# A change to a kernel

A Trainium2 kernel in raw Bass. Each change is traced through the code before it is run; then its result is given, and at the end why.

## The inputs

From the reference program:

~~~python
D_MODEL = 2048
BATCH = 1
SEQ = 256
DEPTH = 2
HEAD_DIM = 128
A_HEADS = 6
A_HALF = HEAD_DIM // 2
A_WIDTH = A_HEADS * HEAD_DIM
B_HEADS = 6
B_WIDTH = B_HEADS * HEAD_DIM
B_Q_RANK = 512
B_KV_RANK = 256
IDX_HEADS = 16
IDX_DIM = 64
TOPK_MAX = 256
C_GROUPS = 4
C_GROUP_DIM = 128
C_WIDTH = C_GROUPS * C_GROUP_DIM
CHUNK = 128
MIX_WIDTH = A_WIDTH + B_WIDTH + C_WIDTH
IN_SIZES = (A_WIDTH, A_WIDTH, A_WIDTH, B_Q_RANK, B_KV_RANK, IDX_DIM, IDX_HEADS, C_WIDTH, C_WIDTH)
IN_COLS = sum(IN_SIZES)
MEM_LEN = 256
X_HEADS = 4
X_DIM = 128
FFN_HIDDEN = ((-(-8 * D_MODEL // 3) + 255) // 256) * 256
REL_BUCKETS = 32
REL_MAX_DIST = 128
REL_HEADS = A_HEADS + B_HEADS
Q_BLOCK = 128
EPS = 1e-6
DEPTH_2 = 1
HEAD_DIM_2 = 64
N_Q_HEADS = D_MODEL // 128
N_KV_HEADS = 4
Q_PER_KV = N_Q_HEADS // N_KV_HEADS
ATTN_W = N_Q_HEADS * HEAD_DIM_2
KV_W = N_KV_HEADS * HEAD_DIM_2
WINDOW = 128
BLOCK = 128
SSM_W = D_MODEL // 2
GROUP = 16
N_GROUPS = SSM_W // GROUP
STATE = 64
NORM_EPS = 1e-6
def setup_inputs(seed=0):
    out = dict(first_inputs(seed))
    for name, value in second_inputs(seed + 1).items():
        if name != "x":
            out[name + "_2"] = value
    return out
def setup_inputs(seed=0):
    import zlib
    import numpy as np
    out = dict(_drawn_inputs(seed))
    spreads = {}
    factors = {'c_ln_g': 2.932,
     'c_ln_b': 6.368,
     'norm_w_2': 8.0,
     'q_norm_w_2': 8.0,
     'k_norm_w_2': 8.0,
     'sinks_2': 8.0,
     'A_re_2': 64.0,
     'A_im_2': 64.0,
     'log_dt_2': 64.0,
     'B_re_2': 64.0,
     'B_im_2': 64.0,
     'C_re_2': 64.0,
     'C_im_2': 64.0,
     'b_glu_2': 53.093}
    for name, (base, spread) in spreads.items():
        noise = np.random.default_rng([zlib.crc32(name.encode()), seed]).standard_normal(out[name].shape)
        drawn = base * np.exp(spread * noise) if base else spread * noise
        out[name] = __import__('jax').numpy.asarray(drawn.astype(out[name].dtype))
    for name, factor in factors.items():
        out[name] = (out[name] * factor).astype(out[name].dtype)
    return out
~~~

## The kernel

This version passes the check below. Parts that the changes do not touch are left out, as marked.

~~~python
import math
from contextlib import ExitStack
import concourse.bass as bass
import numpy as np
from concourse import mybir
F32 = mybir.dt.float32
F32R = mybir.dt.float32r
ALU = mybir.AluOpType
ACT = mybir.ActivationFunctionType
AX = mybir.AxisListType
P = 128
D = 2048
KD = D // P
T = 256
# ... lines 15 to 37 left out
def plan(specs):
    groups, unit = {}, 0
    for n, (name, kchunks, width, form) in enumerate(specs):
# ... lines 41 to 44 left out
NJ = FF // W
START = [(f"mem_{a}{l}", KD, W, form) for l in range(L) for a, form in (("k", "C"), ("v", "T"))]
MG, MU = plan(START)
LAYER = [("cq", KD, W, "T"), ("ckv", KD, 336, "T"), ("qk0", KD, W, "C"), ("qi0", 4, W, "C"), ("uv1", 2, 256, "T"),
         ("qi1", 4, W, "C"), ("uv0", 2, W, "T"), ("qk1", KD, W, "C"), ("uq0", 4, W, "C"), ("uk0", 2, W, "C"),
         ("uq1", 4, 256, "C"), ("uk1", 2, 256, "C"), ("qk2", KD, W, "C"), ("va0", KD, W, "T"), ("va1", KD, 256, "T"),
         ("cv", KD, W, "T"), ("cu", KD, W, "C")]
MIXING = [name for name, *_ in LAYER]
LAYER += [(f"wo{n}", KD, W, "T") for n in range(4)]
LAYER += [("xq", KD, W, "C")] + [(f"xo{n}", 4, W, "T") for n in range(4)]
LAYER += [("gate0", KD, W, "T"), ("up0", KD, W, "T")]
for _j in range(1, NJ):
    LAYER += [(f"gate{_j}", KD, W, "T"), (f"up{_j}", KD, W, "T")]
# ... lines 58 to 62 left out
SECOND = [("q0", KD, W, "T"), ("q1", KD, W, "T"), ("kv", KD, W, "T"), ("u0", KD, W, "C"), ("u1", KD, W, "C")]
SECOND += [("ag0", KD, W, "C"), ("ag1", KD, W, "C")]
for _n in range(4):
    SECOND += [(f"ga{_n}", KD, W, "T"), (f"ap{_n}", 8, W, "T")]
SECOND += [("z0", KD, W, "C"), ("z1", KD, W, "C")]
SECOND += [(f"gs{_n}", KD, W, "T") for _n in range(4)]
# ... lines 69 to 71 left out
SECOND += [(f"out{n}", KD, W, "T") for n in range(4)]
# ... lines 73 to 75 left out
def numbered(names):
    assert len(names) % 2 == 0, len(names)
    return {n: i for i, n in enumerate(names)}
# ... lines 79 to 88 left out
def mixing_steps():
# ... lines 90 to 93 left out
    steps = [(ends[name] + (name not in ("ckv", "cu")), "out", name) for name in MIXING]
# ... lines 95 to 100 left out
    for tag, at, pitch, late in (("b", ends["uk1"] + 2, 2.7, (1, 2, 3, 4)),
                                 ("a", ends["va1"] - 2.4, 2, (1, 1.35, 2.35, 3.35))):
        spaced = [(at + pitch * k + d, n, tag + what, k) for k in range(6)
                  for n, (what, d) in enumerate(zip("LECTV", (0,) + late))]
# ... lines 105 to 109 left out
    for t, at in enumerate((ends["va1"] + 7.7, ends["va1"] + 12.3)):
# ... lines 111 to 113 left out
    steps = [step for step in steps if step[1:] != ("out", "cu")] + [(at, "out", "cu"), (at, "mix", MIX_ORDER[3])]
# ... lines 115 to 117 left out
    if step in ("aL", "aT", "aV", "bL", "bT", "bV"):
        return [f"{step}{at[0]}"]
    if step in ("wL", "wT", "wV"):
# ... lines 121 to 137 left out
NCT = 8
def second_steps():
    steps = [(1, "head_rows"), (5, "head_turns")]
# ... lines 141 to 149 left out
    steps = [(ends[name] + (3 if name == "ag0" else 1), "out", name) for name in names[:-1]] + \
        sorted(steps, key=lambda step: (step[0], step[-1] if len(step) == 3 else -1))
    for n, (name, at) in enumerate((("ag0", 4.5), ("ag1", 2.5))):
# ... lines 153 to 158 left out
        steps += [(at + 1.6, "u_high", n), (at + 2.6, "u_low", n), (at + (4, 6)[n], "u_store", n)]
    pitch = 12.2
    for c in range(NCT):
        scan = [(0, "inputs", c, "re"), (1, "inputs", c, "im"), (11.9, "outputs", c), (12.9, "skip", c)]
        scan += [(0.6 + 0.6 * n, "back", c, n) for n in range(6)]
        scan += [(4.2 + 0.65 * n, "scan", c, n) for n in range(4)]
        scan += [(6.8 + 0.6 * n, "forward", c, n) for n in range(6)]
        if c + 1 < NCT:
            scan += [(2, "stack", c + 1), (8, "b_spread", c + 1), (14, "maps", c + 1)]
        if c + 2 < NCT:
            scan += [(12.6, "turns", c + 2)]
        steps += [(26.5 + pitch * c + at, *step) for at, *step in scan]
    steps += [(26.5 + pitch * 6 + 13.6, "ys_high", 0), (ends["gs3"] - 2.5, "ys_high", 1)]
# ... lines 172 to 177 left out
HIS = {n: i for i, n in enumerate(["bq", "bkv", "xV0", "xV1"] + [f"h{j}" for j in range(NJ)])}
# ... lines 179 to 185 left out
class Pos:
    def __init__(self, layer, turn=None):
        self.layer, self.turn = layer, turn
    def n(self, kind, count):
        per, step, before = COUNTS[kind] if isinstance(kind, str) else (kind, 0, 0)
        if self.layer is None:
            return count
        value = self.layer * per + (before + count)
        return value if self.turn is None or not step else self.turn * step + value
PC, _at = {}, 0
for _name, _n in [("mix_pre_g", KD), ("x_pre_g", KD), ("f_pre_g", KD), ("cq_g", 4),
# ... lines 197 to 206 left out
for _name, _n in [("norm_w", KD), ("mem_g", L * KD), ("q_w", 1), ("k_w", 1), ("b_glu", KD), ("skip", NCT),
# ... lines 208 to 213 left out
def build(nc, stream, x, mem, params, rows, post_g, sparams, sinks, onehot, rel, b_rows, c_pack, out,
          toep_scratch, mem_scratch, turn_scratch, map_scratch, b_scratch, u_scratch):
    ctx = ExitStack()
    with ctx:
        place = [nc.sbuf_base + (-nc.sbuf_base) % 512]
        base = place[0]
        ctx.enter_context(nc.sbuf_tensor("arena", [P, (nc.sbuf_usable_end - base) // 4 - 16], F32))
        def at_offset(name, offset, shape, dt=F32):
            return nc.alloc_sbuf_tensor_at(name, shape, dt, offset=offset)
        def sb(name, shape, dt=F32):
            here = place[0]
            place[0] += (int(np.prod(shape[1:])) * 4 + 63) // 64 * 64
            assert place[0] <= nc.sbuf_usable_end - 64, (name, place[0])
# ... lines 227 to 231 left out
        x_at = place[0]
        xh = sb("xh", [P, KD, T], F32R)
        xl = sb("xl", [P, KD, T], F32R)
        y_at = place[0]
        y = sb("y", [P, NT, D])
        mixT = at_offset("mixT", y_at, [P, KD, T])
        par_at = place[0]
        par = sb("par", [P, NPC])
        row_at = place[0]
        row = sb("row", [P, NBR])
        gpost_at = place[0]
        gpost = sb("gpost", [P, D])
        bias_at = place[0]
# ... lines 245 to 251 left out
        xz = [at_offset(f"xz{n}", x_at + n * 4096, [P, 4, T]) for n in range(2)]
        xe = [at_offset(f"xe{n}", x_at + 8192 + n * 4096, [P, 4, T]) for n in range(2)]
# ... lines 254 to 256 left out
        place[0] += (-place[0]) % 512
        qp_at = place[0]
# ... lines 259 to 261 left out
        r_at = place[0]
# ... lines 263 to 265 left out
        memk_at = place[0]
        cq = sb("cq", [P, NT, W])
        ckv = sb("ckv", [P, NT, 336])
        kk = sb("kk", [P, NT, P])
        memv_at = place[0]
        cv = sb("cv", [P, NT, W])
        kiT = sb("kiT", [P, T])
        sc = sb("sc", [P, NT, T])
        place[0] += (-place[0]) % 512
        cqh = sb("cqh", [P, 4, T], F32R)
        cql = sb("cql", [P, 4, T], F32R)
        ckh = sb("ckh", [P, 2, T], F32R)
        ckl = sb("ckl", [P, 2, T], F32R)
        kmT = at_offset("kmT", memk_at, [P, HX, T])
        vm = at_offset("vm", memv_at, [P, NT, W])
        junk = at_offset("junk", r_at, [P, D])
        qxT = at_offset("qxT", r_at + 8192, [P, HX, T])
        sg = at_offset("sg", r_at, [P, NT, W])
        hm = [at_offset(f"hm{n}", r_at + 4096 * (1 + n), [P, NT, W]) for n in range(2)]
        rsb = sb("rsb", [P, T])
        rs_wide = sb("rs_wide", [P, NT, P])
        made_at = r_at + 12288
# ... lines 288 to 293 left out
        assert made_at + 24576 <= place[0] + 4096
# ... lines 295 to 303 left out
        memT = at_offset("memT", qp_at, [P, KD, T])
        memkv = at_offset("memkv", r_at + 8192, [P, L, 2, 4 * T])
        rsb2 = at_offset("rsb2", par_at, [P, T])
        rs_wide2 = at_offset("rs_wide2", par_at + 1024, [P, NT, P])
        m_at = row_at
        uT = at_offset("uT", m_at, [P, NCT, T])
        rotc = [at_offset("rotc0", m_at + 8192, [P, 4, T]), None]
        rots = [at_offset("rots0", m_at + 12288, [P, 4, T]), None]
        sd = [at_offset(f"sd{n}", m_at + 16384 + 4096 * n, [P, 4, T]) for n in range(2)]
        window = at_offset("window", m_at + 24576, [P, T])
        sink = at_offset("sink", m_at + 25600, [P, NQ])
        QP = at_offset("QP", qp_at, [P, 8, 2, T])
        r_at = qp_at + 16384
        rotc[1] = at_offset("rotc1", r_at + 20480, [P, 4, T])
        rots[1] = at_offset("rots1", r_at + 41984, [P, 4, T])
        assert r_at + 41984 + 4096 <= nc.sbuf_usable_end - 64
        qt = at_offset("qt", r_at, [P, NT, NQ * 64])
        kv = at_offset("kv", r_at + 8192, [P, NT, W])
        kT = at_offset("kT", r_at + 12288, [P, 4, T])
        vpad = at_offset("vpad", r_at + 16384, [P, NT, 4, 2, P])
        attnT = at_offset("attnT", r_at + 24576, [P, 8, T])
        sg2 = at_offset("sg2", r_at + 32768, [P, 4, T])
        cpad = [at_offset(f"cpad{n}", r_at + 36864 + 2560 * n, [P, 5 * P]) for n in range(2)]
        sw = at_offset("sw", gpost_at, [P, 14, 32])
        angle_hi = at_offset("angle_hi", gpost_at + 2048, [P, 32], F32R)
        kdup = at_offset("kdup", y_at + 8192, [P, NT, 4, 2, 64])
        zg = [at_offset(f"zg{n}", y_at + 4096 * n, [P, 4, T]) for n in range(2)]
        ze = [at_offset(f"ze{n}", y_at + 8192 + 4096 * n, [P, 4, T]) for n in range(2)]
        gath = at_offset("gath", qp_at, [P, 8, T], F32R)
        gatl = at_offset("gatl", qp_at + 8192, [P, 8, T], F32R)
        ysh = at_offset("ysh", m_at + 8192, [P, 8, T], F32R)
        ysl = at_offset("ysl", m_at + 16384, [P, 8, T], F32R)
        gsv = at_offset("gsv", qp_at, [P, NT, D])
        sgr = at_offset("sgr", r_at + 32768, [P, NT, W])
        sr = [at_offset(f"sr{n}", r_at + 4096 * n, [P, 4, T]) for n in range(2)]
        st = at_offset("st", r_at + 8192, [P, 4, T])
        b_part = at_offset("b_part", m_at + 25600, [96, 8, 64])
        assert m_at + 27648 <= bias_at + (HA + HB) * T * 4
        b_stack = at_offset("b_stack", r_at + 12288, [96, 2, 4, P], F32R)
        u_stack = at_offset("u_stack", r_at + 16384, [96, 4, T], F32R)
        u_half = [at_offset(f"u_half{n}", m_at + 16384 + 4096 * n, [P, 4, T], F32R) for n in range(2)]
        zs = at_offset("zs", r_at + 24576, [P, 8, T])
        prh = at_offset("prh", r_at, [P, 8, T], F32R)
        prl = at_offset("prl", r_at + 8192, [P, 8, T], F32R)
        acc = [ctx.enter_context(nc.psum_tensor(f"acc{n}", [P, NT, W], F32)) for n in range(2)]
        tp = [ctx.enter_context(nc.psum_tensor(f"tp{n}", [P, 4, T], F32)) for n in range(2)]
        accC = [a[:, :, :].rearrange("p a (b t) -> p (a b) t", t=T) for a in acc]
        def sem(name):
            return ctx.enter_context(nc.semaphore(name))
        raw_loaded = [sem(f"raw_loaded{s}") for s in range(SLOTS)]
        hi_done = sem("hi_done")
# ... lines 355 to 453 left out
        whole = sem("whole")
        angles = sem("angles")
        craw_loaded = sem("craw_loaded")
        maps_made = sem("maps_made")
        maps_stored = sem("maps_stored")
        maps_loaded = sem("maps_loaded")
        maps_cleared = sem("maps_cleared")
        turned = sem("turned")
        turns_stored = [sem(f"turns_stored{n}") for n in range(2)]
        turns_loaded = [sem(f"turns_loaded{n}") for n in range(2)]
        states = sem("states")
        skipped = sem("skipped")
        ys_hi = sem("ys_hi")
# ... lines 467 to 561 left out
        def _(pe):
            def product(pos, g, a_h, a_l, only=None, quad_ready=None, unit_ready=None, also_read=None):
                a = (accC if g.form == "C" else acc)[g.parity]
                for n in range(g.units) if only is None else (only,):
                    if n == 0:
                        pe.wait_ge(acc_read[g.parity], pos.n("acc", g.turn + 1))
                        if also_read is not None:
                            also_read()
                    if unit_ready is not None:
                        unit_ready(n)
                    if quad_ready is not None and n % 2 == 0:
# ... lines 573 to 575 left out
                    for k in range(g.ku):
                        c = n * g.ku + k
                        first, final = c == 0, c == g.kchunks - 1
                        high, low = part_of(hi[s], g, k), part_of(lo[s], g, k)
                        if g.form == "T":
                            for t in range(NT):
                                o = a[:, t, 0:g.width]
                                ah, al = a_h[:, c, t * P:(t + 1) * P], a_l[:, c, t * P:(t + 1) * P]
                                nc.tensor.matmul(o, ah, high, start=first, stop=False)
                                nc.tensor.matmul(o, ah, low, start=False, stop=False)
                                last = nc.tensor.matmul(o, al, high, start=False, stop=final)
                        else:
                            for b in range(g.blocks):
                                o = a[:, b, :]
                                wh, wl = hi[s][:, k, b * P:(b + 1) * P], lo[s][:, k, b * P:(b + 1) * P]
                                nc.tensor.matmul(o, wh, a_h[:, c, :], start=first and b % 2 == 0, stop=False,
                                                 skip_group_check=True)
                                nc.tensor.matmul(o, wh, a_l[:, c, :], start=False, stop=False, skip_group_check=True)
                                last = nc.tensor.matmul(o, wl, a_h[:, c, :], start=False, stop=final,
                                                        skip_group_check=True)
                    last.then_inc(unit_used, 1)
            def last_product(pos, g, a_h, a_l, also_read=None):
                early = g.units - 2
                for n in range(early):
                    product(pos, g, a_h, a_l, only=n, also_read=also_read)
                a = acc[g.parity]
                for t in range(NT):
                    for n in range(early, g.units):
                        if n == 0 and t == 0:
                            pe.wait_ge(acc_read[g.parity], pos.n("acc", g.turn + 1))
                            if also_read is not None:
# ... lines 607 to 610 left out
                        for k in range(KU):
                            c = n * KU + k
                            ah, al = a_h[:, c, t * P:(t + 1) * P], a_l[:, c, t * P:(t + 1) * P]
# ... lines 614 to 641 left out
            def raw_norm(pos, k, tag, turns):
# ... lines 643 to 653 left out
                both = [take_turn(pe, pos, turns[f"{tag}{q}"]) for q in (0, 1)]
                for t in range(NT):
                    for q in (0, 1):
                        pe.wait_ge(h_quads, pos.n(24, 8 * k + 2 * t + q + 1))
                        last = tile(both[q], q, t)
# ... lines 659 to 669 left out
            def branch_products(pos, k, tag, a_h, a_l, quad_ready=None):
                for n in range(4):
                    squared = None if n < 2 else (lambda: pe.wait_ge(out_squares, pos.n(15, 5 * k + n - 1)))
                    if n == 3:
                        last_product(pos, LG[f"{tag}{n}"], a_h, a_l, also_read=squared)
                    else:
                        product(pos, LG[f"{tag}{n}"], a_h, a_l, quad_ready=None if n else quad_ready,
# ... lines 677 to 701 left out
            product(pos, MG["mem_k0"], xh, xl, unit_ready=mem_ready)
            pe.wait_ge(toep_copied, 1)
            for n in range(MG["mem_v0"].units):
                product(pos, MG["mem_v0"], xh, xl, only=n)
# ... lines 706 to 709 left out
            for n in range(MG["mem_k1"].units):
                product(pos, MG["mem_k1"], xh, xl, only=n, quad_ready=lambda q: pe.wait_ge(mem_split, q + 1))
            product(pos, MG["mem_v1"], xh, xl)
            for layer in range(L):
                pos = Pos(layer)
                ready = raw_norm(pos, 0, "pre", LTP)
                for step, *at in MIX:
                    if step == "unit":
                        g, n = at
                        if g is LG["qi0"] and n == 0:
                            after_turn(pe, pos, LTP["bq"])
                            after_turn(pe, pos, LTP["bkv"])
                        if g.kchunks == KD:
                            product(pos, g, xh, xl, only=n, unit_ready=ready if g is LG["cq"] else None)
                        elif g.kchunks == 4:
                            product(pos, g, cqh, cql, only=n)
                        else:
                            product(pos, g, ckh, ckl, only=n)
# ... lines 728 to 823 left out
                branch_products(pos, 0, "wo", xh, xl, lambda q: pe.wait_ge(mix_split, pos.n(4, q + 1)))
                ready = raw_norm(pos, 1, "xpre", LTP)
                product(pos, LG["xq"], xh, xl, unit_ready=ready)
# ... lines 827 to 857 left out
                branch_products(pos, 1, "xo", cqh, cql)
# ... lines 859 to 869 left out
                def hidden(pos, j):
                    product(pos, LG[f"gate{j}"], xh, xl)
                    across(pos, j - 1)
                    product(pos, LG[f"up{j}"], xh, xl)
                    down(pos, j - 1)
                product(pos, LG["gate0"], xh, xl, unit_ready=ready)
                product(pos, LG["up0"], xh, xl)
# ... lines 877 to 887 left out
            product(pos, SG["q0"], xh, xl, unit_ready=ready)
            product(pos, SG["q1"], xh, xl)
# ... lines 890 to 892 left out
            product(pos, SG["kv"], xh, xl)
            for step, *at in SMIX:
                if step == "unit":
                    g, n = at
                    if g is SG["ap0"] and n == 0:
                        pe.wait_ge(ag_split, 2)
                    if g.kchunks == KD:
                        product(pos, g, xh, xl, only=n)
# ... lines 901 to 946 left out
                    last.then_inc(tp_full, 1)
                elif step == "outputs":
                    c = at[0]
                    pe.wait_ge(states, c + 1)
                    pe.wait_ge(maps_loaded, 32 * (c + 1))
                    o = take_turn(pe, pos, STP[f"s{c}_y"])
                    for j in range(4):
                        for m in range(2):
                            last = nc.tensor.matmul(o[:, 0, :], cpad[m][:, j * P:(j + 1) * P], sd[m][:, j, :],
                                                    start=j == 0 and m == 0, stop=j == 3 and m == 1)
                    last.then_inc(tp_full, 1)
            for n in range(2):
                product(pos, SG[f"glub{n}"], ysh, ysl,
                        quad_ready=None if n else lambda q: pe.wait_ge(ys_split, q + 1))
                product(pos, SG[f"glua{n}"], ysh, ysl)
            def mix_quad(q):
# ... lines 963 to 975 left out
            product(pos, SG["out0"], xh, xl, unit_ready=out_ready)
            for n in range(1, 4):
                product(pos, SG[f"out{n}"], xh, xl)
        class Splitter:
            LEAD = SLOTS - 1
            def __init__(self, split):
                self.split, self.next = split, 0
            def ahead(self, pos, g, limit=LU + SLOTS):
                while self.next < min(g.end + self.LEAD, limit):
                    self.split(pos, self.next)
                    self.next += 1
            def before(self, pos, g, n, limit):
                while self.next < min(g.unit + n + 1 + self.LEAD, limit):
                    self.split(pos, self.next)
                    self.next += 1
            def new_layer(self):
                self.next -= LU
        @block.scalar
        def _(act):
# ... lines 995 to 1012 left out
            def squares_in(pos, src, branch=None):
                for t in range(NT):
                    act.drain()
                    if branch is not None:
# ... lines 1017 to 1019 left out
            def across_high(pos, tag, turns, gain, g):
                for q in range(4):
# ... lines 1022 to 1024 left out
                    for c in range(4):
                        last = nc.scalar.activation(xh[:, 4 * q + c, :], o[:, c, :], ACT.Copy, scale=gain(4 * q + c))
# ... lines 1027 to 1030 left out
            def raw_norm(pos, k, tag, turns, gain, g):
                for q in range(4):
# ... lines 1033 to 1035 left out
                    for c in range(4):
                        last = nc.scalar.activation(xh[:, 4 * q + c, :], o[:, c, :], ACT.Copy, scale=gain(4 * q + c))
# ... lines 1038 to 1040 left out
            def squares_out(pos, branch, groups, added=False):
                for n, g in enumerate(groups):
# ... lines 1043 to 1090 left out
            mem_g = lambda l, c: spar[:, SC["mem_g"].start + l * KD + c:SC["mem_g"].start + l * KD + c + 1]
            for q in range(4):
# ... lines 1093 to 1097 left out
                for c in range(4):
                    last = nc.scalar.activation(xh[:, 4 * q + c, :], o[:, c, :], ACT.Copy, scale=mem_g(0, 4 * q + c))
# ... lines 1100 to 1108 left out
            for q in range(4):
# ... lines 1110 to 1114 left out
                for c in range(4 * q, 4 * q + 4):
                    last = nc.scalar.activation(xh[:, c, :], memT[:, c, :], ACT.Copy, scale=mem_g(1, c))
# ... lines 1117 to 1140 left out
            for layer in range(L):
# ... lines 1142 to 1270 left out
                for i in range(NT):
                    act.wait_ge(x_values, pos.n(2, i + 1))
                    nc.scalar.activation(cqh[:, :, i * P:(i + 1) * P],
# ... lines 1274 to 1305 left out
                if layer < L - 1:
# ... lines 1307 to 1309 left out
                    units.next = LG[f"down{NJ - 4}_3"].end + units.LEAD
                    for j in (NJ - 2, NJ - 1):
                        hidden(pos, j)
                else:
                    act.dma_start(craw[:, :, :, :].rearrange("p m s w -> p (m s w)"), c_pack).then_inc(craw_loaded, 16)
                    for j in range(1, NJ):
# ... lines 1316 to 1335 left out
                        if makes:
                            cos_, sin_ = made[c % 2][:, 0, :, :], made[c % 2][:, 1, :, :]
# ... lines 1338 to 1343 left out
                            nc.scalar.activation(sin_, turn_a[:, :, :], ACT.Sin, scale=2 * math.pi)
# ... lines 1345 to 1367 left out
                        if j == 1:
                            act.wait_ge(maps_made, 1)
                            act.dma_start(map_scratch.rearrange("p m s w -> p (m s w)"),
# ... lines 1371 to 1397 left out
            def mix_high(q):
                o = see_turn(act, pos, STP[f"mix{q}"])
                nc.scalar.activation(xh[:, 4 * q:4 * q + 4, :], o[:, :, :], ACT.Copy).then_inc(mix_hi, 1)
            q_w, k_w = spar[:, SC["q_w"]], spar[:, SC["k_w"]]
            def w_exps(k):
                S = P * (k // 4 + 1)
                act.wait_ge(max_ready, pos.n(12, k + 1))
                for r in range(4):
                    nc.scalar.activation(ze[k % 2][:, r, 0:S], zg[k % 2][:, r, 0:S], ACT.Exp,
                                         bias=nmx[k % 2][:, r:r + 1], accum_out=sm[k % 2][:, r:r + 1])
                nc.scalar.activation(esk[k % 2], snk[k % 2], ACT.Exp).then_inc(exp_ready, 1)
            def load_maps(c):
                for m in range(2):
                    act.dma_start(cpad[m][:, :].rearrange("p (j w) -> p j w", w=160)[:, :, 0:32],
                                  map_scratch[:, m, 4 * c:4 * c + 4, :]).then_inc(maps_loaded, 16)
            for step, *at in SMIX:
                if step == "unit":
                    units.before(pos, *at, SU)
                elif step == "out":
                    name = at[0]
                    n = int(name[-1])
                    if name in ("ga0", "ga1", "ga2", "ga3"):
# ... lines 1420 to 1467 left out
                elif step == "turns":
# ... lines 1469 to 1472 left out
                    act.dma_start(flat(rotc[c % 2]), turn_scratch[c:c + 1, :, 0, :].rearrange("c p w -> (c p) w"))\
                       .then_inc(turns_loaded[c % 2], 16)
                    act.dma_start(flat(rots[c % 2]), turn_scratch[c:c + 1, :, 1, :].rearrange("c p w -> (c p) w"))\
                       .then_inc(turns_loaded[c % 2], 16)
                    if c == 0:
                        act.wait_ge(maps_stored, 16)
                        act.wait_ge(maps_cleared, 1)
                        load_maps(0)
                elif step == "stack":
                    c = at[0]
                    if c:
                        see_turn(act, pos, STP[f"s{c - 1}_im"])
                    act.wait_ge(u_stored, 32 if c < 4 else 64)
                    for k, m in enumerate((0, 1, 0)):
                        act.dma_start(u_stack[32 * k:32 * k + 32, :, :].bitcast(F32),
                                      u_scratch[m, c, :, :].rearrange("(j r) t -> r j t", r=32)).then_inc(stack_loaded, 16)
                    for k, m in enumerate((0, 0, 1)):
# ... lines 1490 to 1516 left out
                elif step == "ys_high":
# ... lines 1518 to 1522 left out
                    nc.scalar.activation(ysh[:, half, :], uT[:, half, :], ACT.Copy).then_inc(ys_hi, 1)
# ... lines 1524 to 1547 left out
        def _(dve):
            def split(pos, u):
# ... lines 1550 to 1552 left out
                nc.vector.tensor_tensor(lo[s][:, :, 0:w], raw[s][:, :, 0:w], hi[s][:, :, 0:w].bitcast(F32),
                                        ALU.subtract).then_inc(split_done, 1)
            units = Splitter(split)
            def norm(pos, k, tag, turns, gain, src, g, keep=None):
# ... lines 1557 to 1561 left out
                for q in range(4):
# ... lines 1563 to 1566 left out
                    if keep is not None:
                        nc.vector.tensor_copy(keep[:, 4 * q:4 * q + 4, :], o[:, :, :])
                    for c in range(4):
                        last = nc.vector.scalar_tensor_tensor(xl[:, 4 * q + c, :], o[:, c, :], gain(4 * q + c),
                                                              xh[:, 4 * q + c, :].bitcast(F32), ALU.mult, ALU.subtract)
                    last.then_inc(tp_read[turns[f"{tag}{q}"] % 2], 1)
            def gains(n):
                return gpost[:, n * W:(n + 1) * W].unsqueeze(1).to_broadcast([P, NT, W])
            def branch_out(pos, k, groups, add=False):
# ... lines 1576 to 1580 left out
                for n, g in enumerate(groups):
# ... lines 1582 to 1688 left out
            nc.vector.tensor_copy(rs_wide[:, :, :], rs.unsqueeze(2).to_broadcast([P, NT, P])).then_inc(mem_spread, 1)
# ... lines 1690 to 1760 left out
            for layer in range(L):
# ... lines 1762 to 1773 left out
                for step, *at in MIX:
# ... lines 1775 to 1833 left out
                    elif step == "top":
                        i, first, final = at
# ... lines 1836 to 1940 left out
                    elif step == "out" and at[0] == "cu":
                        a = see_group(dve, pos, LG["cu"])
                        nc.vector.tensor_tensor(lg[0][:, :, :], a[:, :, :], rsb[:, :].unsqueeze(1).to_broadcast([P, 4, T]),
# ... lines 1944 to 1949 left out
                    elif step == "mix":
# ... lines 1951 to 1955 left out
                        nc.vector.tensor_tensor(xl[:, 4 * s:4 * s + 4, :], mixT[:, 4 * n:4 * n + 4, :],
                                                xh[:, 4 * s:4 * s + 4, :].bitcast(F32), ALU.subtract)\
# ... lines 1958 to 1964 left out
                def x_maxima(i, m):
# ... lines 1966 to 1969 left out
                    pair = slice(2 * m, 2 * m + 2)
                    o = tp[LTP[f"xL{i}"] % 2]
                    nc.vector.tensor_reduce(mx[i][:, pair], o[:, pair, :], AX.X, ALU.max)
                    dve.drain()
                    nc.vector.tensor_scalar(nmx[i][:, pair], mx[i][:, pair], rsx[:, i:i + 1], -1.0, ALU.mult, ALU.mult)\
                      .then_inc(x_max, 1)
                def x_rows(i, m):
# ... lines 1977 to 1980 left out
                    pair = slice(2 * m, 2 * m + 2)
                    nc.vector.reciprocal(rc[i][:, pair], sm[i][:, pair])
                    dve.drain()
                    nc.vector.tensor_tensor(xe[i][:, pair, :], xe[i][:, pair, :],
                                            rc[i][:, pair].unsqueeze(2).to_broadcast([P, 2, T]), ALU.mult)\
# ... lines 1986 to 1994 left out
                for i in range(NT):
                    dve.wait_ge(x_hi, pos.n("hi", HIS[f"xV{i}"] + 1))
                    nc.vector.tensor_tensor(cql[:, :, i * P:(i + 1) * P],
                                            acc[LG["xq"].parity][:, i, :].rearrange("p (a b) -> p a b", b=P),
                                            cqh[:, :, i * P:(i + 1) * P].bitcast(F32), ALU.subtract).then_inc(x_split, 1)
                branch_out(pos, 1, [LG[f"xo{n}"] for n in range(4)])
                raw_norm(pos, 2, "fpre", LTP, lambda c: pcol("f_pre_g", c), LG["gate0"])
                def across(pos, j):
                    dve.wait_ge(x_hi, pos.n("hi", HIS[f"h{j}"] + 1))
                    o = tp[LTP[f"h{j}"] % 2]
                    high, low = (h2h, h2l) if j == NJ - 1 else (hTh, hTl)
                    nc.vector.tensor_tensor(low[:, :, :], o[:, :, :], high[:, :, :].bitcast(F32), ALU.subtract)\
# ... lines 2007 to 2035 left out
                if layer < L - 1:
# ... lines 2037 to 2044 left out
                    units.next = LG[f"down{NJ - 4}_3"].end + units.LEAD
                    for j in (NJ - 2, NJ - 1):
                        hidden(pos, j)
                else:
                    def make_maps(part):
                        gain = [ssm[:, 1 + m, :].unsqueeze(2).to_broadcast([P, 4 * NCT, 32]) for m in range(2)]
                        first, other = ctmp[0][:, :, :], ctmp[1][:, :, :]
# ... lines 2052 to 2058 left out
                        if part == 1:
                            dve.drain()
                            nc.vector.tensor_tensor(maps[:, 0, :, :], first, other, ALU.subtract)
                        if part == 4:
                            nc.vector.scalar_tensor_tensor(maps[:, 1, :, :], first, -1.0, other, ALU.mult, ALU.subtract)\
                              .then_inc(maps_made, 1)
                    for j in range(1, NJ):
# ... lines 2066 to 2071 left out
                        elif c < NCT:
                            units.before(pos, g, 3, LU + SLOTS)
                            dve.wait_ge(whole, c + 1)
                            nc.vector.scalar_tensor_tensor(turn_a[:, :, :], turn_b[:, :, :], ROUND, turn_a[:, :, :],
                                                           ALU.subtract, ALU.subtract)
                            units.before(pos, g, 4, LU + SLOTS)
                            dve.drain()
                            for b, s in enumerate(range(4 * c, 4 * c + 4)):
                                nc.vector.scalar_tensor_tensor(turn_a[:, b, :], iota[:, :], ssm[:, 4, s:s + 1],
                                                               turn_a[:, b, :], ALU.mult, ALU.subtract)
# ... lines 2082 to 2087 left out
                        if j == NJ - 1:
                            units.before(pos, LG[f"up{j}"], 4, LU + SLOTS)
                            dve.wait_ge(b_high, 1)
                            nc.vector.tensor_tensor(b_half[1][:, :], b_raw[:, :], b_half[0][:, :].bitcast(F32), ALU.subtract)\
# ... lines 2092 to 2099 left out
            dve.wait_ge(par2_loaded, 16)
            raw_norm(pos, 0, "norm", STP, lambda c: spar[:, SC["norm_w"].start + c:SC["norm_w"].start + c + 1], SG["q0"],
                     add=True)
            units.before(pos, SG["q0"], 7, SU)
            dve.wait_ge(in_roots, pos.n("norm", NT))
            nc.vector.tensor_copy(rs_wide2[:, :, :], rs.unsqueeze(2).to_broadcast([P, NT, P])).then_inc(rs_spread, 1)
            dve.wait_ge(b_stored, 32)
            for m in range(2):
                last = nc.vector.memset(cpad[m][:, :], 0.0)
            last.then_inc(maps_cleared, 1)
            ahead("q1")
            for name in ("q0", "q1"):
                after_group(dve, pos, SG[name])
            sq = y[:, 0, :]
            nc.vector.tensor_tensor(sq, flat(qt), flat(qt), ALU.mult)
            dve.drain()
            nc.vector.tensor_reduce(qss[:, 0:32], sq.rearrange("p (n d) -> p n d", d=64), AX.X, ALU.add)\
# ... lines 2117 to 2122 left out
            def by_rows(name, out):
                g = SG[name]
                a = see_group(dve, pos, g)
                return nc.vector.tensor_tensor(out, a[:, :, :], rsb2[:, :].unsqueeze(1).to_broadcast([P, 4, T]),
                                               ALU.mult).then_inc(acc_read[g.parity], 1)
            def head_rows():
# ... lines 2129 to 2135 left out
                nc.vector.tensor_tensor(rows_, rows_, qrs[:, 0:32].unsqueeze(2).to_broadcast([P, 32, 64]), ALU.mult)
# ... lines 2137 to 2139 left out
                for t in range(NT):
                    keys = kv[:, t, 0:256].rearrange("p (g d) -> p g d", d=64)
                    vals = kv[:, t, 256:512].rearrange("p (g d) -> p g d", d=64)
                    roots_ = qrs[:, 32 + 4 * t:36 + 4 * t].unsqueeze(2).to_broadcast([P, 4, 64])
# ... lines 2144 to 2147 left out
            def w_max(k):
# ... lines 2149 to 2152 left out
                nc.vector.scalar_tensor_tensor(zg[k % 2][:, :, 0:S], o[:, :, 0:S], SCALE_A,
                                               window[:, T - S:T].unsqueeze(1).to_broadcast([P, 4, S]),
# ... lines 2155 to 2161 left out
                nc.vector.tensor_tensor(snk[k % 2], sinks_, mx[k % 2], ALU.subtract).then_inc(max_ready, 1)
            for step, *at in SMIX:
# ... lines 2164 to 2172 left out
                elif step == "w_weights":
# ... lines 2174 to 2181 left out
                    nc.vector.tensor_tensor(e, e, rc[k % 2].unsqueeze(2).to_broadcast([P, 4, S]), ALU.mult)\
# ... lines 2183 to 2201 left out
                elif step == "u_low":
                    n = at[0]
                    dve.wait_ge(u_hi, n + 1)
                    nc.vector.tensor_tensor(u_half[1][:, :, :], uT[:, 4 * n:4 * n + 4, :], u_half[0][:, :, :].bitcast(F32),
                                            ALU.subtract).then_inc(u_low, 1)
# ... lines 2207 to 2214 left out
                elif step == "ag_low":
                    n = at[0]
                    dve.wait_ge(ag_hi, n + 1)
                    nc.vector.tensor_tensor(gatl[:, 4 * n:4 * n + 4, :], attnT[:, 4 * n:4 * n + 4, :],
                                            gath[:, 4 * n:4 * n + 4, :].bitcast(F32), ALU.subtract)\
                      .then_inc(ag_split, 1)
                elif step == "back":
                    c, n = at
                    cos_, sin_ = rotc[c % 2][:, :, :], rots[c % 2][:, :, :]
                    if n == 0:
                        dve.wait_ge(turns_loaded[c % 2], 32 * (c // 2 + 1))
                        o = see_turn(dve, pos, STP[f"s{c}_re"])
                        nc.vector.tensor_tensor(sr[0][:, :, :], o[:, :, :], sin_, ALU.mult)
                    elif n == 1:
                        o = tp[STP[f"s{c}_re"] % 2]
                        nc.vector.tensor_tensor(sd[0][:, :, :], o[:, :, :], cos_, ALU.mult)\
                          .then_inc(tp_read[STP[f"s{c}_re"] % 2], 1)
                    elif n == 2:
                        o = see_turn(dve, pos, STP[f"s{c}_im"])
                        nc.vector.tensor_tensor(st[:, :, :], o[:, :, :], sin_, ALU.mult)
                    elif n == 3:
                        o = tp[STP[f"s{c}_im"] % 2]
                        nc.vector.tensor_tensor(sd[1][:, :, :], o[:, :, :], cos_, ALU.mult)\
                          .then_inc(tp_read[STP[f"s{c}_im"] % 2], 1)
                        dve.drain()
                    elif n == 4:
                        nc.vector.tensor_tensor(sd[0][:, :, :], sd[0][:, :, :], st[:, :, :], ALU.add)
                    else:
                        nc.vector.tensor_tensor(sd[1][:, :, :], sd[1][:, :, :], sr[0][:, :, :], ALU.subtract)
                        dve.drain()
                elif step == "scan":
                    c, n = at
                    m = n // 2
                    for j in (2 * (n % 2), 2 * (n % 2) + 1):
                        s = 4 * c + j
                        nc.vector.tensor_tensor_scan(sr[m][:, j, :], ssm[:, 0, s:s + 1].to_broadcast([P, T]),
                                                     sd[m][:, j, :], 0.0, ALU.mult, ALU.add)
                    if n == 3:
                        dve.drain()
                elif step == "forward":
                    c, n = at
                    cos_, sin_ = rotc[c % 2][:, :, :], rots[c % 2][:, :, :]
                    if n == 0:
                        nc.vector.tensor_tensor(sd[0][:, :, :], sr[0][:, :, :], cos_, ALU.mult)
                    elif n == 1:
                        nc.vector.tensor_tensor(st[:, :, :], sr[1][:, :, :], sin_, ALU.mult)
                    elif n == 2:
                        nc.vector.tensor_tensor(sd[1][:, :, :], sr[0][:, :, :], sin_, ALU.mult)
                    elif n == 3:
                        nc.vector.tensor_tensor(sr[1][:, :, :], sr[1][:, :, :], cos_, ALU.mult)
                        dve.drain()
                    elif n == 4:
                        nc.vector.tensor_tensor(sd[0][:, :, :], sd[0][:, :, :], st[:, :, :], ALU.subtract)
                    else:
                        nc.vector.tensor_tensor(sd[1][:, :, :], sd[1][:, :, :], sr[1][:, :, :], ALU.add)
                        dve.drain().then_inc(states, 1)
                elif step == "ys":
                    n = at[0]
                    half = slice(4 * n, 4 * n + 4)
                    dve.wait_ge(ys_hi, n + 1)
                    nc.vector.tensor_tensor(ysl[:, half, :], uT[:, half, :], ysh[:, half, :].bitcast(F32), ALU.subtract)\
# ... lines 2276 to 2283 left out
            for n in range(2):
# ... lines 2285 to 2300 left out
                nc.vector.tensor_tensor(prl[:, 4 * n:4 * n + 4, :], sg2[:, :, :], prh[:, 4 * n:4 * n + 4, :].bitcast(F32),
                                        ALU.subtract).then_inc(glu_split, 1)
            def merged_low(n):
                dve.wait_ge(mix_hi, pos.n(4, n + 1))
                o = tp[STP[f"mix{n}"] % 2]
                nc.vector.tensor_tensor(xl[:, 4 * n:4 * n + 4, :], o[:, :, :], xh[:, 4 * n:4 * n + 4, :].bitcast(F32),
                                        ALU.subtract).then_inc(tp_read[STP[f"mix{n}"] % 2], 1)
# ... lines 2308 to 2330 left out
        def _(pool):
# ... lines 2332 to 2345 left out
            def load_parameters(at, row_):
                pool.dma_start(par[:, :], params[at:at + P, :]).then_inc(par_loaded, 16)
                pool.dma_start(row[:, :], rows[row_:row_ + 1, :].to_broadcast([P, NBR])).then_inc(par_loaded, 16)
# ... lines 2349 to 2351 left out
            pool.dma_start(toep_scratch[row_:16 * row_].rearrange("(p w) -> p w", w=row_),
                           toep_scratch[0:row_].unsqueeze(0).to_broadcast([15, row_])).then_inc(toep_spread, 16)
# ... lines 2354 to 2358 left out
            for layer in range(L):
                pos = Pos(layer)
                def load_gain(k):
# ... lines 2362 to 2366 left out
                    pool.dma_start(gpost[:, :], post_g[at:at + 1, :].to_broadcast([P, D]))\
# ... lines 2368 to 2435 left out
            pool.dma_start(sink[:, :], sinks.to_broadcast([P, NQ])).then_inc(sink_loaded, 16)
# ... lines 2437 to 2534 left out
def kernel(**inputs):
# ... lines 2536 to 2565 left out
    map_scratch = nc.dram_tensor("map_scratch", (P, 2, 4 * NCT, 32), F32, kind="Internal").ap()
# ... lines 2567 to 2571 left out
~~~

## The check

Each version is built for the chip and then run in the instruction-level simulator with its race detector on. The run must end, and the outputs must be finite and agree with the reference within bounds. A version can fail by a data race, a semaphore race, a deadlock, NaN or inf, wrong values, a read of memory that it has not written, or a refusal by the build. The simulator fills memory that was never written with NaN and refuses most reads of bytes that still belong to an earlier tile.

## Change 1, to the kernel above

~~~diff
--- before.py
+++ after.py
@@ -272,8 +272,10 @@
         kiT = sb("kiT", [P, T])
         sc = sb("sc", [P, NT, T])
         place[0] += (-place[0]) % 512
+        cq_at = place[0]
         cqh = sb("cqh", [P, 4, T], F32R)
         cql = sb("cql", [P, 4, T], F32R)
+        ck_at = place[0]
         ckh = sb("ckh", [P, 2, T], F32R)
         ckl = sb("ckl", [P, 2, T], F32R)
         kmT = at_offset("kmT", memk_at, [P, HX, T])
@@ -345,6 +347,10 @@
         zs = at_offset("zs", r_at + 24576, [P, 8, T])
         prh = at_offset("prh", r_at, [P, 8, T], F32R)
         prl = at_offset("prl", r_at + 8192, [P, 8, T], F32R)
+        pairs = [(xh, at_offset("xhl", x_at, [P, 2, KD, T], F32R)),
+                 (cqh, at_offset("cqhl", cq_at, [P, 2, 4, T], F32R)),
+                 (ckh, at_offset("ckhl", ck_at, [P, 2, 2, T], F32R)),
+                 (ysh, at_offset("yshl", m_at + 8192, [P, 2, 8, T], F32R))]
         acc = [ctx.enter_context(nc.psum_tensor(f"acc{n}", [P, NT, W], F32)) for n in range(2)]
         tp = [ctx.enter_context(nc.psum_tensor(f"tp{n}", [P, 4, T], F32)) for n in range(2)]
         accC = [a[:, :, :].rearrange("p a (b t) -> p (a b) t", t=T) for a in acc]
@@ -585,14 +591,14 @@
                                 nc.tensor.matmul(o, ah, low, start=False, stop=False)
                                 last = nc.tensor.matmul(o, al, high, start=False, stop=final)
                         else:
+                            both = next(pair for high, pair in pairs if high is a_h)
                             for b in range(g.blocks):
                                 o = a[:, b, :]
                                 wh, wl = hi[s][:, k, b * P:(b + 1) * P], lo[s][:, k, b * P:(b + 1) * P]
-                                nc.tensor.matmul(o, wh, a_h[:, c, :], start=first and b % 2 == 0, stop=False,
+                                nc.tensor.matmul(o, wl, a_h[:, c, :], start=first and b % 2 == 0, stop=False,
                                                  skip_group_check=True)
-                                nc.tensor.matmul(o, wh, a_l[:, c, :], start=False, stop=False, skip_group_check=True)
-                                last = nc.tensor.matmul(o, wl, a_h[:, c, :], start=False, stop=final,
-                                                        skip_group_check=True)
+                                last = nc.tensor.matmul(o.unsqueeze(1).to_broadcast([P, 2, T]), wh, both[:, :, c, :],
+                                                        start=False, stop=final, skip_group_check=True)
                     last.then_inc(unit_used, 1)
             def last_product(pos, g, a_h, a_l, also_read=None):
                 early = g.units - 2
~~~

### Trace

1. The diff, hunk by hunk.
 - Hunk 1 records `cq_at` before `cqh` and `ck_at` before `ckh`. It allocates nothing.
 - Hunk 2 adds four aliases: `xhl` [P,2,16,256] at `x_at`, `cqhl` [P,2,4,256] at `cq_at`, `ckhl` [P,2,2,256] at `ck_at`, and `yshl` [P,2,8,256] at `m_at + 8192`. Each is keyed by its high tensor.
 - Hunk 3 changes the C form of `product`. Three 256-column matmuls per block become one 256-column matmul with `wl`, then one with `wh` whose moving operand is [P,2,256] and whose output is `o` repeated with step 0. It touches the banks of `acc0` and `acc1`. `unit_used` stays.

2. Does `xhl[:, 1]` name the bytes of `xl`? `xh` takes 16*256*4 = 16384 bytes. `sb` rounds up to 64, and 16384 is a multiple, so `xl` starts at `x_at + 16384`. The second half of `xhl` starts at 16*256 = 4096 elements, also 16384 bytes. `x_at = place[0]` is taken directly before `xh`, so the bytes match.

3. The other three pairs: `cqh` is 4*256*4 = 4096 bytes and `cql` follows it, with the alias half at 1024 elements = 4096 bytes. `ckh` is 2*256*4 = 2048 bytes and `ckl` follows, while `ck_at` is read after `cql` has been placed. `ysh` is at `m_at + 8192` with 8192 bytes, and `ysl` is at `m_at + 16384`. The name `m_at` has the same value as at the `ysh` definition, because no printed line between them reassigns it. All four line up. No alias extends beyond its original pair, so no SBUF is added.

4. Does every C-form call find its pair? `MG` form C (`mem_k*`) passes `xh`. Layer groups with 16 chunks pass `xh`; `qi*` and `uq*` have 4 chunks and pass `cqh`; `uk*` has 2 chunks and passes `ckh`; `uv*` is T form. `xq` passes `xh`. In the second part, `u*`, `ag*` and `z*` have 16 chunks and pass `xh`. `glub*` and `glua*` pass `ysh`, which is in the list whichever form they have. `gath` serves `ap*`, which are T form, and T form never evaluates `next`. The calls using `prh` and the lines defining its groups are left out. The printed C calls all match by identity, since the tensor objects themselves are passed.

5. Inside the generator, `high` and `pair` are local to it. `high is a_h` therefore compares the list's tensor and does not disturb the `high` set by `part_of`. The name `both` is also used in the separate function `raw_norm`, with no clash.

6. Operand rules. The first matmul has a 128x128 stationary operand `wl` and a moving operand [P,256]. The second has `wh` and moving `both[:, :, c, :]`, with free pattern [4096,2],[1,256] for `xhl`. That is 512 moving columns, which meets the moving limit of 512. Partition comes from dim 0 alone, and both inputs are F32R as before. The step of 4096 elements is below the 16-bit limit, and the free walk stays within the alias row of 8192 elements.

7. The output `o` is 256 fp32 inside one bank. Each `acc` is [P,2,512], so `accC` blocks 0 and 1 share bank 0 of the tensor and blocks 2 and 3 share bank 1. The repeated output has 512 elements naming 256 addresses, with no crossing of the 2 KiB boundary. The output count is 512, within one matmul's limit.

8. Written bits at the first chunk, c=0. At b=0, `wl` has `start=True`: it clears the bank's bits, writes columns 0..255 and sets their bits. Then `wh` runs with `start=False`. Elements 0..255 of its stream add `wh*xh`, and elements 256..511 name the same columns and add `wh*xl`. At b=1, `wl` has `start=False`; the bits of columns 256..511 are clear, so it overwrites and sets them, and the repeated output then adds twice. At b=2 `start=True` opens the other bank, and b=3 follows b=1. For `uq1` and `uk1`, width 256 gives two blocks, which are the first two cases.

9. Middle and last chunks. At c=7 of 16 all bits are set, so three terms are added per column. At c=15 the repeated matmul carries `stop=True`; the other matmul has `stop=False`. The stop flag has no effect on the bits. Per chunk the sum is wl·xh + wh·xh + wh·xl, the same three products in another order, a rounding-size change.

10. Can one instruction add twice to one element? If destination values were gathered once before both passes, the second pass would replace the first and `wh*xh` would vanish, a gross error in every C group. The Trainium skill's PSUM page describes a matmul without `first_mm` as adding where the bit is set and overwriting where it is clear, element by element. The skill also describes one column streaming per cycle. The two visits to a column are 256 columns apart. The skill does not state the case of an output that repeats an address; its warning about repeated destinations concerns DMA. By the element rule the sum is complete. This point stays less certain than the others.

11. Would the repeated output be wrong at the start? The moved order matters: the `start` flag sits on the plain `wl` matmul, so no clearing or first overwrite ever falls on a repeated output. Had the bits been clear at the `wh` matmul, the element rule would still overwrite and then add.

12. Ordering. `wl` is now read first in a block. The unit waits at the head of the unit are partly left out (lines 573 to 575), but they precede `for k`, and nothing inside the old k loop waited between `wh` and `wl`. The low activation half was read in the same k and b as now. The `unit_ready` and `quad_ready` callbacks run before the k loop, so they precede the merged read just as they preceded the old one.

13. Which chunks are read? `both[:, :, c, :]` takes only chunk c of each half, so a unit does not reach into quads not yet split. The reads equal the old `a_h[:, c, :]` and `a_l[:, c, :]`.

14. Release. `last` is now the repeated `wh` matmul, still the final one of block `g.blocks-1`. Matmuls complete in program order, so its `unit_used` increment also covers the `wl` read. One increment per unit remains, so counts and `acc_read` waits are unchanged.

15. Weighing. Addresses, pairs, waits and counts close. The riskiest access is the step-0 output of the second matmul. It is closed by the `start=False` after a plain `wl` write together with the per-element accumulate rule. Should it not hold, wrong values in all C groups would come first, with a builder refusal second. The forecast is a pass, with considerable doubt on that single point.

Verdict before the run: it passes the check (chance of passing: 57 in 100).

### Result

The version was refused by the build.

~~~text
AssertionError: Matmult output 0 (acc0): the access pattern [[1024, 128], [0, 2], [1, 256]] ([step, count] pairs, steps in elements) names some elements more than once. No semaphore wait can go between two writes of one instruction, and bass does not define which of them stays (an accumulating DMA loses additions). Name each element once, or split the instruction into several, each waiting for the one before to complete.
  line 2575, in kernel: build(nc, *ins, out, toep_scratch, mem_scratch, turn_scratch, map_scratch, b_scratch, u_scratch)
  line 567, in build: @block.tensor
  line 708, in _: product(pos, MG["mem_k0"], xh, xl, unit_ready=mem_ready)
  line 600, in product: last = nc.tensor.matmul(o.unsqueeze(1).to_broadcast([P, 2, T]), wh, both[:, :, c, :],
~~~

## Why change 1 failed

Another version passed the same check. Against the failing version (the hunks that bear on the fault; 8 others are left out):

~~~diff
--- before.py
+++ after.py
@@ -272,10 +272,8 @@
         kiT = sb("kiT", [P, T])
         sc = sb("sc", [P, NT, T])
         place[0] += (-place[0]) % 512
-        cq_at = place[0]
         cqh = sb("cqh", [P, 4, T], F32R)
         cql = sb("cql", [P, 4, T], F32R)
-        ck_at = place[0]
         ckh = sb("ckh", [P, 2, T], F32R)
         ckl = sb("ckl", [P, 2, T], F32R)
         kmT = at_offset("kmT", memk_at, [P, HX, T])
@@ -347,10 +345,6 @@
         zs = at_offset("zs", r_at + 24576, [P, 8, T])
         prh = at_offset("prh", r_at, [P, 8, T], F32R)
         prl = at_offset("prl", r_at + 8192, [P, 8, T], F32R)
-        pairs = [(xh, at_offset("xhl", x_at, [P, 2, KD, T], F32R)),
-                 (cqh, at_offset("cqhl", cq_at, [P, 2, 4, T], F32R)),
-                 (ckh, at_offset("ckhl", ck_at, [P, 2, 2, T], F32R)),
-                 (ysh, at_offset("yshl", m_at + 8192, [P, 2, 8, T], F32R))]
         acc = [ctx.enter_context(nc.psum_tensor(f"acc{n}", [P, NT, W], F32)) for n in range(2)]
         tp = [ctx.enter_context(nc.psum_tensor(f"tp{n}", [P, 4, T], F32)) for n in range(2)]
         accC = [a[:, :, :].rearrange("p a (b t) -> p (a b) t", t=T) for a in acc]
@@ -591,14 +584,14 @@
                                 nc.tensor.matmul(o, ah, low, start=False, stop=False)
                                 last = nc.tensor.matmul(o, al, high, start=False, stop=final)
                         else:
-                            both = next(pair for high, pair in pairs if high is a_h)
                             for b in range(g.blocks):
                                 o = a[:, b, :]
                                 wh, wl = hi[s][:, k, b * P:(b + 1) * P], lo[s][:, k, b * P:(b + 1) * P]
-                                nc.tensor.matmul(o, wl, a_h[:, c, :], start=first and b % 2 == 0, stop=False,
+                                nc.tensor.matmul(o, wh, a_h[:, c, :], start=first and b % 2 == 0, stop=False,
                                                  skip_group_check=True)
-                                last = nc.tensor.matmul(o.unsqueeze(1).to_broadcast([P, 2, T]), wh, both[:, :, c, :],
-                                                        start=False, stop=final, skip_group_check=True)
+                                nc.tensor.matmul(o, wh, a_l[:, c, :], start=False, stop=False, skip_group_check=True)
+                                last = nc.tensor.matmul(o, wl, a_h[:, c, :], start=False, stop=final,
+                                                        skip_group_check=True)
                     last.then_inc(unit_used, 1)
             def last_product(pos, g, a_h, a_l, also_read=None):
                 early = g.units - 2
~~~

The message names the second matmul of the C form: its output is `o.unsqueeze(1).to_broadcast([P, 2, T])`. `accC` gives `o` 256 consecutive fp32 in a partition row of 1024, so the output pattern is `[[1024, 128], [0, 2], [1, 256]]`. That makes 512 writes per partition on 256 addresses: each is named twice, once for the `xh` half of `both` and once for the `xl` half. The first trip through `product(pos, MG["mem_k0"], xh, xl, unit_ready=mem_ready)` meets the assertion while the kernel is built.

The deciding rule comes from the message: name each element of an output once, because no wait can go between two writes of one instruction and bass does not define which stays. The skill pages state a similar rule only for a DMA destination. The PSUM page's add or overwrite per element says nothing of one instruction that repeats an address.

The repair restores three matmuls per block, each with plain `o` as output; `wh` times `a_h` and `wh` times `a_l` are separate instructions again. `pairs`, `cq_at` and `ck_at` go with it. This cures the cause: the repeated output is gone, and the later additions rest on `start=False`.

On a chip. The build refuses this version, so no program exists and nothing reaches a chip.

The trace in hindsight. Step 10 is where it went wrong. It asked "Can one instruction add twice to one element?" and answered "By the element rule the sum is complete", after setting the repeated-destination warning aside because it "concerns DMA". That stretched a rule about a matmul adding to what earlier matmuls left into one about two writes inside a single instruction, and assumed that the builder accepts such an output.

The printed `o.unsqueeze(1).to_broadcast([P, 2, T])` showed the step of 0 with a count of 2. Step 7 even counted "512 elements naming 256 addresses", yet tested only the bank boundary and the 512-element limit of one matmul. Step 6 tested the inputs and gave the output pattern no legality test. Steps 8 and 9 had already used the assumption, letting the repeated output add `wh*xh` and then `wh*xl` to the same columns, and step 11 carried it on.

Step 15 did name this operand as the riskiest, but called it "closed" by `start=False` and the per-element rule, neither of which makes the pattern legal. It listed "a builder refusal second", behind wrong values. A refusal comes before any value is computed, so that ranking was wrong too. The byte counts of the four aliases in steps 2 and 3 are correct.

To carry over. When a change folds two accumulating matmuls into one by broadcasting the output, write out the output's [step, count] pairs: a step of 0 with a count above 1 names elements twice, and the builder refuses it. Repeating a source is a different matter from repeating a destination.
